# A change to a kernel

A Trainium2 kernel in raw Bass for eight cores. Each change is traced through the code before it is run; then its result is given, and at the end why.

## The inputs

From the reference program:

~~~python
D_MODEL = 1024
BATCH = 8
SEQ = 8192
DEPTH = 1
EPS = 1e-6
D_FF = 2816
A_WIDTH = 1024
A_GROUPS = 8
A_GROUP_DIM = A_WIDTH // A_GROUPS
A_CHUNK = 128
B_HEADS = 4
B_KEY_DIM = D_MODEL // 2
B_VAL_DIM = D_MODEL
B_HEAD_K = B_KEY_DIM // B_HEADS
B_HEAD_V = B_VAL_DIM // B_HEADS
B_GATE_RANK = 16
B_GATE_TAU = 16.0
B_CHUNK = 64
IN_SIZES = (A_WIDTH, A_WIDTH,
            B_KEY_DIM, B_KEY_DIM,
            B_VAL_DIM, B_VAL_DIM,
            B_GATE_RANK,
            2 * D_MODEL)
D_IN = sum(IN_SIZES)
kernel_name = "hybrid_gmlp_gla_macaron_block"
def setup_inputs(seed: int = 0) -> dict:
    key = jax.random.key(seed)
    ks = iter(jax.random.split(key, 32))
    L = DEPTH
    def w(shape, fan_in):
        return jax.random.normal(next(ks), shape, jnp.float32) * fan_in ** -0.5
    def gain(shape):
        return 1.0 + 0.1 * jax.random.normal(next(ks), shape, jnp.float32)
    def small(shape, scale):
        return scale * jax.random.normal(next(ks), shape, jnp.float32)
    return {
        "x": jax.random.normal(next(ks), (BATCH, SEQ, D_MODEL), jnp.float32),
        "ffn1_norm": gain((L, D_MODEL)),
        "ffn1_w_in": w((L, D_MODEL, 2 * D_FF), D_MODEL),
        "ffn1_w_out": w((L, D_FF, D_MODEL), D_FF),
        "mix_norm": gain((L, D_MODEL)),
        "w_in": w((L, D_MODEL, D_IN), D_MODEL),
        "b_gate": small((L, 2 * D_MODEL), 0.1),
        "a_ln_gain": gain((L, A_WIDTH)),
        "a_ln_bias": small((L, A_WIDTH), 0.02),
        "a_w_s": w((L, A_GROUPS, A_CHUNK, A_CHUNK), A_CHUNK),
        "a_b_s": gain((L, A_GROUPS, A_CHUNK)),
        "b_w_alpha": w((L, B_GATE_RANK, B_KEY_DIM), B_GATE_RANK),
        "b_b_alpha": small((L, B_KEY_DIM), 0.5),
        "b_head_norm": gain((L, B_HEADS, B_HEAD_V)),
        "w_proj_a": w((L, A_WIDTH, D_MODEL), A_WIDTH),
        "w_proj_b": w((L, B_VAL_DIM, D_MODEL), B_VAL_DIM),
        "w_o": w((L, D_MODEL, D_MODEL), D_MODEL),
        "ffn2_norm": gain((L, D_MODEL)),
        "ffn2_w_in": w((L, D_MODEL, 2 * D_FF), D_MODEL),
        "ffn2_w_out": w((L, D_FF, D_MODEL), D_FF),
        "final_norm": gain((D_MODEL,)),
    }
~~~

## The kernel

This version passes the check below. Parts that the changes do not touch are left out, as marked.

~~~python
import numpy as np
from contextlib import ExitStack
import concourse.bass as bass
import concourse.mybir as mybir
from concourse.bass_utils import run_bass_kernel_spmd
F32 = mybir.dt.float32
BF16 = mybir.dt.bfloat16
AF = mybir.ActivationFunctionType
ALU = mybir.AluOpType
AX = mybir.AxisListType
D = 1024
DFF = 2816
NF = DFF // 128
T = 512
SEQ = 8192
EPS = 1e-6
QSCALE = 128 ** -0.5
NRING = 4
PAD = 128
C_U, C_VA, C_Q, C_K, C_VB, C_R, C_ALR, C_G = 0, 1024, 2048, 2560, 3072, 4096, 5120, 5136
MW_NAMES = ["k", "q", "vb0", "vb1", "va0", "va1", "r0", "r1", "u0", "u1",
            "g0", "p0", "g1", "p1", "g2", "p2", "g3", "p3", "wo0", "wo1"]
MW = {n: i for i, n in enumerate(MW_NAMES)}
TAB_SET = {"exp": "natural_log_exp_and_others", "silu": "silu_and_others", "gelu": "gelu_and_others"}
SHARED = {
# ... lines 26 to 31 stand in the diff
    "s_decay": ("dec_exp", "dec_ln", "e1", "e2"),
    "s_norm": ("sq0", "ln0", "rstd0", "end_square", "end_ln", "end_rstd"),
    "p_pow": ("rs_mean", "rs_pow", "var_eps", "ln_pow", "ss_pow"),
    "t_first": ("in_a", "in_b", "row_a", "sum0", "ws_sum"),
    "t_decay": ("alr_mm", "dec_mm"),
    "t_end": ("end_mm", "end_sum"),
    "t_attn": ("sc_mm", "kv_mm", "o_mm", "kt_mm", "ogt_mm"),
    "t_gate": ("g_mm", "pa_mm", "pb_mm"),
}
SEMAPHORE = {name: group for group, names in SHARED.items() for name in names}
class Signals:
    def __init__(self, nc, es, known):
        self.nc, self.es, self.known = nc, es, known
        self.sems, self.count, self.found = {}, {}, {}
    def sem(self, name):
        if name not in self.sems:
            self.sems[name] = self.es.enter_context(self.nc.semaphore(name))
            self.count[name] = 0
        return self.sems[name]
    def up(self, name, *key):
        group = SEMAPHORE.get(name, name)
        s = self.sem(group)
        self.count[group] += 1
        self.found[(name,) + key] = (group, self.count[group])
        return s, 1
    def dma(self, name, *key):
        s = self.sem(name)
        self.count[name] += 16
# ... lines 60 to 63 left out
    def at(self, name, *key):
        if self.known is None:
            return self.sem("counting"), 1
        name, value = self.known[(name,) + key]
        return self.sem(name), value
    def put(self, key, what):
        self.found[key] = what
    def get(self, *key):
        return 0 if self.known is None else self.known[key]
def write_program(nc, es, S, n_pass):
# ... lines 74 to 88 left out
    bs_d = dram_in("bs_bc", (128, 1024))
    hg_d = dram_in("hg_bc", (128, 1024))
    wal_d = dram_in("wal4", (128, 512))
    umask_d = dram_in("umask", (128, 128))
    y_d = nc.dram_tensor("y", [n_pass, 4, 128, 2 * T], F32, kind="ExternalOutput").ap()
    w_scr = {k: nc.dram_tensor("s_" + k, [v.shape[0], 128, v.shape[2] + PAD], BF16, kind="Internal").ap()
             for k, v in w_src.items()}
    def sb(name, shape, dt):
        return es.enter_context(nc.sbuf_tensor("sb_" + name, list(shape), dt))
    X = [sb(f"x{i}", (128, 8, T), F32) for i in range(3)]
    H = [sb(f"h{i}", (128, 8, T), BF16) for i in range(2)]
    Bt = sb("Bt", (128, NF, T), BF16)
    uT = sb("uT", (128, 8, T), BF16)
    mt = sb("mt", (128, 8, T), BF16)
    vbm = sb("vbm", (128, 8, 512), BF16)
    ogT = sb("ogT", (128, 4, 8, 128), BF16)
    kptm = sb("kptm", (128, 4, 4, 128), BF16)
    EE = sb("EE", (128, 8192), BF16)
    ring = sb("ring", (128, NRING, 4096), BF16)
    ta = sb("ta", (128, 4, T), F32)
    tq = sb("tq", (128, 2, T), F32)
    acc = sb("acc", (128, T), F32)
    rstd = sb("rstd", (128, T), F32)
    tabA = sb("tabA", (128, 8, 128), F32)
    Tst = sb("Tst", (128, 4, 256), F32)
    hgB = sb("hgB", (128, 1024), F32)
    WsTm = sb("WsTm", (128, 8, 128), BF16)
# ... lines 116 to 121 stand in the diff
    smask = sb("smask", (128, T), BF16)
    cols = sb("cols", (128, 96), F32)
    small = sb("small", (128, 176), F32)
    rq = sb("rq", (128, 80), F32)
    ps = [es.enter_context(nc.psum_tensor(f"ps{b}", [128, 512], F32)) for b in range(8)]
    CN = {"F1": 0, "MX": 8, "F2": 16, "FIN": 24}
    CN_BG, CN_LG, CN_LB, CN_BA = 32, 64, 72, 80
    eps_c = cols[:, 60:61]
    one_c = cols[:, 61:62]
    bgh = small[:, 0:16]
    negh = small[:, 16:32]
    dcol = small[:, 32:48]
    nba = small[:, 48:52]
    def bn6(s):
        return small[:, 56 + 24 * s:68 + 24 * s]
    def mv(s):
        return small[:, 68 + 24 * s:70 + 24 * s]
    def ss(s):
        return small[:, 72 + 24 * s:76 + 24 * s]
    Gf = Bt[:].rearrange("p c n -> p (c n)").bitcast(F32)
    EEf = EE[:].bitcast(F32)
    def Gv(s, half):
        return Gf[:, s * 1024 + half * 512:s * 1024 + half * 512 + 512]
    def G2(s):
        return Gf[:, s * 1024:s * 1024 + 1024]
    def E1(h):
        return EEf[:, 1024 * h:1024 * h + 512]
# ... lines 149 to 162 left out
    def tok(s):
        return slice(s * 128, (s + 1) * 128)
# ... lines 165 to 173 left out
    rs0 = [rstd[:], Tst[:, 0:2, :].rearrange("p h n -> p (h n)"), Tst[:, 2:4, :].rearrange("p h n -> p (h n)")]
# ... lines 175 to 198 left out
    def tensor_program(e):
        held = [None] * 8
        turn = [0]
        def bank(mm, key, freed):
            b = turn[0] % 8
            turn[0] += 1
            if held[b]:
                e.wait_ge(*S.at(*held[b]))
            held[b] = freed
            S.put(("bank", mm) + key, b)
            return b
# ... lines 210 to 219 left out
        def col(i):
            return slice(i * 128, i * 128 + 128)
# ... lines 222 to 242 left out
        def in_unit(blk, j):
            u = ("F1A", "f1i", j)
            W = weights(u) if j > 1 else wview(u, 8, 512)
            if j == 0:
                e.wait_ge(*S.at("raw_h", blk, 7))
            for jj in range(2):
                c = 2 * j + jj
                b = bank("in_a", (blk, c), ("in_scaled", blk, c))
                rows(ps[b][:], W, col(jj), lambda kc: Hx[blk][:, kc, :]).then_inc(*S.up("in_a", blk, c))
                b = bank("in_b", (blk, c), ("in_gated", blk, c))
                rows(ps[b][:], W, col(2 + jj), lambda kc: Hx[blk][:, kc, :]).then_inc(*S.up("in_b", blk, c))
            unit_done(u, "in_b", blk, 2 * j + 1)
        def row_a(m, blk):
            u = ("F1A", "f1o", m)
            W = weights(u)
            b = bank("row_a", (blk, m), ("row_a_out", blk, m))
            for kc in range(NF):
                if m == 0 and kc in (0, 14, 18, 20, 21):
                    e.wait_ge(*S.at("in_gated", blk, {0: 13, 14: 17, 18: 19, 20: 20, 21: 21}[kc]))
                ins = e.matmul(ps[b][:], W[:, kc, :], hid[blk][kc], start=kc == 0, stop=kc == NF - 1)
            ins.then_inc(*S.up("row_a", blk, m))
            unit_done(u, "row_a", blk, m)
        def ws_sums(part):
            for half in range(2):
                if part == 0:
                    wsb.append(bank("ws_sum", (half,), ("tabA",)))
                e.wait_ge(*S.at("ws_part", part))
                ins = e.matmul(ps[wsb[half]][:], ones_b[:], hi_st[:, half * 512:half * 512 + 512],
# ... lines 271 to 287 stand in the diff
            e.wait_ge(*S.at("q_dec", p, 3))
            for h in range(4):
                ins = e.matmul(ps[b][:, col(h)], kp(h)[:, tok(s)], qo(h)[:, tok(s)])
            ins.then_inc(*S.up("sc_mm", p, s))
        def k_transposed(p, s):
            b = bank("kt_mm", (p, s), ("kt", p, s))
            e.wait_ge(*S.at("k_dec", p, 3))
            if p == 0:
                e.wait_ge(*S.at("ident"))
            for h in range(4):
                ins = e.transpose(ps[b][:].bitcast(BF16)[:, 128 * h:128 * h + 128], kp(h)[:, tok(s)], ident[:])
            ins.then_inc(*S.up("kt_mm", p, s))
        def o_transposed(p, s):
            b = bank("ogt_mm", (p, s), ("og_t", p, s))
            e.wait_ge(*S.at("og", p, s, 3))
            for g in range(8):
                ins = e.transpose(ps[b][:].bitcast(BF16)[:, 128 * g:128 * g + 128], og(s % 2)[:, 128 * g:128 * g + 128],
                                  ident[:])
            ins.then_inc(*S.up("ogt_mm", p, s))
        def kv(p, s):
            e.wait_ge(*S.at("kt", p, s))
            for hp in range(2):
                b = bank("kv_mm", (p, s, hp), ("t_new", p, s, 2 * hp + 1))
                e.wait_ge(*S.at("vb", p, s, hp))
                for h in (2 * hp, 2 * hp + 1):
                    o = (h % 2) * 256
                    ins = e.matmul(ps[b][:, o:o + 256], kptm[:, h, s, :], vbm[:, 2 * s + hp, o:o + 256])
                ins.then_inc(*S.up("kv_mm", p, s, hp))
# ... lines 316 to 336 left out
        def mixer(p, hi):
# ... lines 338 to 385 left out
                rows(ps[b][:], W, col(m % 4), lambda kc: H[hi][:, kc, :]).then_inc(*S.up("u_mm", p, m))
                unit_done(u, "u_mm", p, m)
                if m == 1:
                    o_transposed(p, 3)
            for m in range(8):
                j, jj = divmod(m, 2)
                ug, up_ = (p, "mw", MW[f"g{j}"]), (p, "mw", MW[f"p{j}"])
                W = weights(ug)
                for br in range(2):
                    b = bank("g_mm", (p, m, br), ("g_tanh", p, m, br))
                    rows(ps[b][:], W, col(2 * br + jj), lambda kc: H[hi][:, kc, :]).then_inc(*S.up("g_mm", p, m, br))
                unit_done(ug, "g_mm", p, m, 1)
                W = weights(up_)
                b = bank("pa_mm", (p, m), ("pa", p, m))
                for kc in range(8):
                    if m == 0 and kc in (0, 4, 6, 7):
                        e.wait_ge(*S.at("u", p, {0: 3, 4: 5, 6: 6, 7: 7}[kc]))
                    ins = e.matmul(ps[b][:], W[:, kc, col(jj)], uT[:, kc, :], start=kc == 0, stop=kc == 7)
                ins.then_inc(*S.up("pa_mm", p, m))
                b = bank("pb_mm", (p, m), ("pb", p, m))
                if m == 0:
                    for s in range(4):
                        e.wait_ge(*S.at("og_t", p, s))
                rows(ps[b][:], W, col(2 + jj), lambda kc: ogT[:, :, kc, :]).then_inc(*S.up("pb_mm", p, m))
                unit_done(up_, "pb_mm", p, m)
                if p == 0 and 3 <= m:
                    decay(1, 1, m - 3)
# ... lines 413 to 420 stand in the diff
                W = weights(u)
                b = bank("wo_mm", (p, m), ("x_mix", p, m))
                for kc in range(8):
                    if m == 0 and kc in (0, 6, 7) or m == 1 and kc == 0:
                        e.wait_ge(*S.at("merged", p, {0: 5, 6: 6, 7: 7}[kc]))
                    ins = e.matmul(ps[b][:], W[:, kc, col(m % 4)], mt[:, kc, :], start=kc == 0, stop=kc == 7)
                ins.then_inc(*S.up("wo_mm", p, m))
                unit_done(u, "wo_mm", p, m)
        def ffn_in(f, blk, hi, tag, kind, cs):
            for c in cs:
                j, jj = divmod(c, 2)
                u = (tag, kind, j)
                W = weights(u)
                if c == 0:
                    e.wait_ge(*S.at("norm_h", f, blk, 7))
                b = bank("fa_mm", (f, blk, c), ("silu", f, blk, c))
                rows(ps[b][:], W, col(jj), lambda kc: H[hi][:, kc, :]).then_inc(*S.up("fa_mm", f, blk, c))
                b = bank("fb_mm", (f, blk, c), ("gated", f, blk, c))
                rows(ps[b][:], W, col(2 + jj), lambda kc: H[hi][:, kc, :]).then_inc(*S.up("fb_mm", f, blk, c))
                unit_done(u, "fb_mm", f, blk, c)
        def ffn_row(f, blk, tag, kind, m):
            u = (tag, kind, m)
            W = weights(u)
            b = bank("row_mm", (f, blk, m), ("x_ffn", f, blk, m))
            for kc in range(NF):
                if m == 0 and kc in (0, 14, 18, 20, 21):
                    e.wait_ge(*S.at("gated", f, blk, {0: 13, 14: 17, 18: 19, 20: 20, 21: 21}[kc]))
# ... lines 448 to 450 left out
        def ffn_out(f, blk, tag, kind, dec=None):
            for m in range(8):
                ffn_row(f, blk, tag, kind, m)
                if dec and 1 <= m <= 5:
                    decay(dec[0], dec[1], m - 1)
        e.wait_ge(*S.at("zero"))
        zb = bank("zero_mm", (), None)
        for _ in range(8):
            e.matmul(ps[zb][:], ring[:, 3, 0:128], ring[:, 3, 0:512])
        sums = bank("sum0", (), ("rstd0",))
        first_unit(0, 0)
        first_unit(1, 0)
        first_unit(0, 1)
        wsb = []
        for blk, j in [(1, 1), (0, 2), (2, 0), (2, 1), (1, 2), (2, 2)]:
            in_unit(blk, j)
        for j in range(3, 11):
            for blk in range(3):
                in_unit(blk, j)
        for m in range(6):
            for blk in range(3):
                row_a(m, blk)
            if 2 <= m <= 4:
                ws_sums(m - 2)
        row_a(6, 0)
        row_a(7, 0)
        row_a(6, 1)
# ... lines 478 to 488 stand in the diff
            if p == 0:
                mix_out(0)
                hp = 1
            elif p == 1:
                ffn_in("F2", 0, 1 - hp, p, "f2i", range(1))
                mix_out(1)
                ffn_in("F2", 0, 1 - hp, p, "f2i", range(1, NF))
                ffn_out("F2", 0, p, "f2o", (2, hp))
            elif p < LAST:
                ffn_in("F1", p + 1, 1 - hp, p, "f1i", range(1))
                mix_out(p)
                ffn_in("F1", p + 1, 1 - hp, p, "f1i", range(1, NF))
                ffn_out("F1", p + 1, p, "f1o")
                ffn_in("F2", p - 1, hp, p, "f2i", range(NF))
                ffn_out("F2", p - 1, p, "f2o", (p + 1, 1 - hp))
                hp = 1 - hp
            else:
                ffn_in("F2", p - 1, 1 - hp, p, "f2i", range(1))
                mix_out(p)
                ffn_in("F2", p - 1, 1 - hp, p, "f2i", range(1, NF))
                ffn_out("F2", p - 1, p, "f2o")
                ffn_in("F2", p, hp, "END", "f2i", range(NF))
                for m in range(4):
                    ffn_row("F2", p, "END", "f2o", m)
                for half in range(2):
                    tk = slice(half * 256, half * 256 + 256)
                    for m in range(4, 8):
# ... lines 516 to 518 left out
                        rows(ps[b][:, 0:256], W, slice(0, 128), lambda kc: Bt[:, kc, tk], NF).then_inc(
# ... lines 520 to 522 left out
                    e.matmul(ps[b][:, 0:256], ones_b[:], tq[:, half, :].bitcast(BF16)[:, 0:256]).then_inc(
                        *S.up("end_sum", half))
    def scalar_program(e):
# ... lines 526 to 541 left out
        def square(kind, blk, c, ready):
# ... lines 543 to 552 left out
            e.activation(out=tq[:, c % 2, :], in_=x[:, c, :], func=AF.Square).then_inc(
                *S.up("square", kind, blk, c))
        def silu_a(blk, c):
            tables("silu")
            i = S.get("tp", blk, c)
            e.wait_ge(*S.at("in_scaled", blk, c))
            e.activation(out=ta[:, i, :], in_=ta[:, i, :], func=AF.Silu).then_inc(*S.up("in_silu", blk, c))
        def decay_head(blk, h):
            t = temp("dec", (blk, h), ("scan", blk, h))
            tables("exp")
            e.wait_ge(*S.at("dec_mm", blk, h))
            e.activation(out=t, in_=ps[S.get("bank", "dec_mm", blk, h)][:], func=AF.Exp, scale=-1.0,
                         bias=nba[:, h:h + 1]).then_inc(*S.up("dec_exp", blk, h))
            e.wait_ge(*S.at("dec_exp", blk, h))
            e.activation(out=t, in_=t, func=AF.Ln, bias=one_c).then_inc(*S.up("dec_ln", blk, h))
        def decay_exp(blk, h):
            tables("exp")
            e.wait_ge(*S.at("scan", blk, h))
            e.activation(out=E1(h), in_=E2(h), func=AF.Exp, scale=-1.0 / 16.0).then_inc(*S.up("e1", blk, h))
            e.wait_ge(*S.at("e1", blk, h))
            e.activation(out=E2(h), in_=E2(h), func=AF.Exp, scale=1.0 / 16.0).then_inc(*S.up("e2", blk, h))
        def vb(p, s, half):
            e.wait_ge(*S.at("vb_mm", p, s, half))
            e.copy(out=vbm[:, 2 * s + half, :], in_=ps[S.get("bank", "vb_mm", p, s, half)][:]).then_inc(
                *S.up("vb", p, s, half))
        def k_copy(p, s):
            e.wait_ge(*S.at("kt_mm", p, s))
            e.copy(out=kptm[:, :, s, :], in_=ps[S.get("bank", "kt_mm", p, s)][:].bitcast(BF16)[:, 0:512].rearrange(
                "p (h n) -> p h n", h=4)).then_inc(*S.up("kt", p, s))
        def o_copy(p, s):
            e.wait_ge(*S.at("ogt_mm", p, s))
            e.copy(out=ogT[:, s, :, :], in_=ps[S.get("bank", "ogt_mm", p, s)][:].bitcast(BF16).rearrange(
                "p (g n) -> p g n", g=8)).then_inc(*S.up("og_t", p, s))
        def state(p, s):
            for h in range(4):
                e.wait_ge(*S.at("t_new", p, s, h))
                e.activation(out=Sbf(s + 1)[:, 256 * h:256 * h + 256], in_=Tst[:, h, :], func=AF.Copy,
                             scale=dcol[:, 4 * h + s:4 * h + s + 1]).then_inc(*S.up("sbf", p, s + 1, h))
        def va(p, s, half):
            tables("gelu")
            e.wait_ge(*S.at("va_mm", p, s, half))
            e.activation(out=Gv(s, half), in_=ps[S.get("bank", "va_mm", p, s, half)][:], func=AF.Gelu).then_inc(
                *S.up("va", p, s, half))
        def o_squares(p, s):
            for hp in range(2):
                e.wait_ge(*S.at("o_mm", p, s, hp))
                for h in (2 * hp, 2 * hp + 1):
                    t = temp("o_sq", (p, s, h), ("o_sq", p, s, h))
                    e.activation(out=t[:, 0:256], in_=ps[S.get("bank", "o_mm", p, s, hp)][:, (h % 2) * 256:(h % 2) * 256 + 256],
                                 func=AF.Square, accum_out=ss(s)[:, h:h + 1]).then_inc(*S.up("o_sq", p, s, h))
        def r_tanh(p, s, half):
# ... lines 604 to 606 left out
            e.activation(out=t, in_=ps[S.get("bank", "r_mm", p, s, half)][:], func=AF.Tanh, scale=0.5).then_inc(
                *S.up("r_tanh", p, s, half))
        def u_gelu(p, m):
# ... lines 610 to 612 left out
            e.activation(out=t, in_=ps[S.get("bank", "u_mm", p, m)][:], func=AF.Gelu).then_inc(*S.up("u_gelu", p, m))
        def g_tanh(p, m, br):
# ... lines 615 to 617 left out
            e.activation(out=t, in_=ps[S.get("bank", "g_mm", p, m, br)][:], func=AF.Tanh,
                         bias=bgh[:, 8 * br + m:8 * br + m + 1], scale=0.5).then_inc(*S.up("g_tanh", p, m, br))
        def silu(f, blk, c):
# ... lines 621 to 623 left out
            e.activation(out=t, in_=ps[S.get("bank", "fa_mm", f, blk, c)][:], func=AF.Silu).then_inc(
                *S.up("silu", f, blk, c))
        def norm_squares(kind, blk):
            for c in range(8):
                if kind == "F1":
                    ready = (f"x{buf(blk)}{c // 2}", blk)
                elif kind == "MX":
                    ready = ("row_a_out", blk, c) if blk < 3 else ("x_ffn", "F1", blk, c)
                elif kind == "F2":
# ... lines 633 to 645 left out
        e.activation(out=rstd[:], in_=ps[S.get("bank", "sum0")][:], func=AF.Ln, bias=eps_c, scale=1.0 / D).then_inc(
# ... lines 647 to 663 left out
        for blk, j in [(1, 1), (0, 2), (2, 0), (2, 1), (1, 2), (2, 2)] + \
# ... lines 665 to 670 left out
        for h in range(4):
            decay_head(0, h)
            decay_exp(0, h)
        for p in range(n_pass):
# ... lines 675 to 680 left out
            else:
                e.wait_ge(*S.at("t_zero"))
            e.wait_ge(*S.at("q_dec", p, 0))
            e.copy(out=Sbf(0), in_=Tst[:].rearrange("p h n -> p (h n)")).then_inc(*S.up("sbf", p, 0, 3))
# ... lines 685 to 688 left out
            vb(p, 1, 0)
            vb(p, 1, 1)
            k_copy(p, 2)
            k_copy(p, 3)
            state(p, 0)
            vb(p, 2, 0)
            vb(p, 2, 1)
            state(p, 1)
            vb(p, 3, 0)
            vb(p, 3, 1)
            state(p, 2)
            for s in range(4):
                va(p, s, 0)
                va(p, s, 1)
            for s in range(4):
                o_squares(p, s)
                r_tanh(p, s, 0)
                r_tanh(p, s, 1)
                if s > 0:
                    o_copy(p, s - 1)
            if p >= 2:
                fill = norm_squares("F1", p + 1) if not last else norm_squares("F2", p - 1)
            for m in range(8):
                u_gelu(p, m)
                if m == 1:
                    o_copy(p, 3)
                next(fill, None)
# ... lines 716 to 727 stand in the diff
                for c in range(1, NF):
                    silu("F2", 0, c)
                    if c == 1:
                        fill = norm_squares("MX", 2)
                    next(fill, None)
                    next(fill, None)
                nxt = 2
            elif not last:
                fill = norm_squares("F2", p - 1)
                for c in range(NF):
                    silu("F1", p + 1, c)
                    if c > 0:
                        next(fill, None)
                        next(fill, None)
                for _ in norm_squares("MX", p + 1):
                    pass
                for c in range(NF):
                    silu("F2", p - 1, c)
                nxt = p + 1
            else:
                fill = norm_squares("F2", p)
                silu("F2", p - 1, 0)
                for c in range(1, NF):
                    silu("F2", p - 1, c)
                    next(fill, None)
                    next(fill, None)
                for _ in norm_squares("FIN", p - 1):
# ... lines 755 to 760 left out
            for h in range(4):
                decay_head(nxt, h)
                decay_exp(nxt, h)
# ... lines 764 to 769 left out
        for half in range(2):
            tk = slice(half * 256, half * 256 + 256)
# ... lines 772 to 777 left out
            e.activation(out=rstd[:, tk], in_=ps[S.get("bank", "end_sum", half)][:, 0:256], func=AF.Ln, bias=eps_c,
# ... lines 779 to 781 left out
    def vector_program(e):
# ... lines 783 to 791 left out
        def sq_add(kind, blk, c):
# ... lines 793 to 795 left out
            e.tensor_tensor(out=acc[:], in0=acc[:], in1=tq[:, c % 2, :], op=ALU.add).then_inc(
                *S.up("sq_add", kind, blk, c))
        def sums_to_pool(kind, blk, t):
# ... lines 799 to 804 left out
            e.tensor_reduce(out=R[:, 0:16], in_=t.rearrange("p (t n) -> p t n", t=16), axis=AX.X,
                            op=ALU.add).then_inc(*S.up("rs_part", n))
# ... lines 807 to 811 left out
            e.tensor_reduce(out=rq[0:32, 64:80], in_=R[0:32, :].rearrange("p (q t) -> p t q", q=4), axis=AX.X,
                            op=ALU.add).then_inc(*S.up("rs_sum", kind, blk))
# ... lines 814 to 821 left out
        def norm(kind, blk, hi=None):
# ... lines 823 to 840 left out
            e.wait_ge(*S.at(*arrived))
            e.tensor_scalar(out=Hx[blk][:, c, :], in0=X[blk][:, c, :], scalar1=cols[:, c:c + 1], scalar2=None,
                            op0=ALU.mult).then_inc(*S.up("raw_h", blk, c))
        def cast_piece(j, c):
            e.wait_ge(*S.at(f"wf{c}", j))
            e.tensor_copy(out=ring[:, j, 512 * c:512 * c + 512], in_=EEf[:, 512 * c:512 * c + 512]).then_inc(
                *S.up("w_cast", j, c))
        def in_scale(blk, c):
            i = tp[0] % 4
            tp[0] += 1
            S.put(("tp", blk, c), i)
            e.wait_ge(*S.at("in_a", blk, c))
            e.tensor_tensor(out=ta[:, i, :], in0=ps[S.get("bank", "in_a", blk, c)][:], in1=rs0[blk],
                            op=ALU.mult).then_inc(*S.up("in_scaled", blk, c))
        def in_gate(blk, c):
            e.wait_ge(*S.at("in_silu", blk, c))
            e.wait_ge(*S.at("in_b", blk, c))
            e.tensor_tensor(out=hid[blk][c], in0=ps[S.get("bank", "in_b", blk, c)][:],
                            in1=ta[:, S.get("tp", blk, c), :], op=ALU.mult).then_inc(*S.up("in_gated", blk, c))
        def row_a(m, blk):
            i = tp[0] % 4
            tp[0] += 1
            e.wait_ge(*S.at("row_a", blk, m))
            e.tensor_tensor(out=ta[:, i, :], in0=ps[S.get("bank", "row_a", blk, m)][:], in1=rs0[blk],
                            op=ALU.mult).then_inc(*S.up("row_a_scaled", blk, m))
            e.wait_ge(*S.at("row_a_scaled", blk, m))
            e.scalar_tensor_tensor(out=X[blk][:, m, :], in0=ta[:, i, :], scalar=0.5, in1=X[blk][:, m, :],
# ... lines 868 to 874 stand in the diff
                                 op0=ALU.mult, op1=ALU.add).then_inc(*S.up("scan", blk, h))
        def chunk_decay(blk, h):
            e.wait_ge(*S.at("e1", blk, h))
            e.tensor_copy(out=dcol[:, 4 * h:4 * h + 4],
                          in_=E1(h).rearrange("p (s n) -> p s n", s=4)[:, :, 127]).then_inc(*S.up("dcol", blk, h))
        def x_row(done, mm, mmkey, dst):
            e.wait_ge(*S.at(mm, *mmkey))
            e.scalar_tensor_tensor(out=dst, in0=ps[S.get("bank", mm, *mmkey)][:], scalar=0.5, in1=dst,
                                   op0=ALU.mult, op1=ALU.add).then_inc(*S.up(*done))
        def gated(f, blk, c):
            e.wait_ge(*S.at("silu", f, blk, c))
            e.wait_ge(*S.at("fb_mm", f, blk, c))
            e.tensor_tensor(out=Bt[:, c, :], in0=ps[S.get("bank", "fb_mm", f, blk, c)][:],
                            in1=ta[:, S.get("ta", "f", f, blk, c), :], op=ALU.mult).then_inc(
                                *S.up("gated", f, blk, c))
        def score_mask(p, s):
            e.wait_ge(*S.at("sc_mm", p, s))
            e.tensor_tensor(out=scm(s).rearrange("p (h n) -> p h n", h=4),
                            in0=ps[S.get("bank", "sc_mm", p, s)][:].rearrange("p (h n) -> p h n", h=4),
                            in1=mask1[:].unsqueeze(1).to_broadcast([128, 4, 128]), op=ALU.mult).then_inc(
                                *S.up("scm", p, s))
        def state(p, s):
            for h in range(4):
                if h % 2 == 0:
                    e.wait_ge(*S.at("kv_mm", p, s, h // 2))
                e.wait_ge(*S.at("sbf", p, s, h if s else 3))
                sc = 1.0 if s == 0 else dcol[:, 4 * h + s - 1:4 * h + s]
                o = (h % 2) * 256
                e.scalar_tensor_tensor(out=Tst[:, h, :], in0=Tst[:, h, :], scalar=sc,
                                       in1=ps[S.get("bank", "kv_mm", p, s, h // 2)][:, o:o + 256],
                                       op0=ALU.mult, op1=ALU.add).then_inc(*S.up("t_new", p, s, h))
# ... lines 906 to 917 left out
        def r_gated(p, s, half):
# ... lines 919 to 921 left out
            e.scalar_tensor_tensor(out=Gv(s, half), in0=ta[:, S.get("ta", "r", p, s, half), :], scalar=1.0,
                                   in1=ps[S.get("bank", "r_mm", p, s, half)][:], op0=ALU.add,
                                   op1=ALU.mult).then_inc(*S.up("r_gated", p, s, half))
        def o_gated(p, s):
# ... lines 926 to 928 left out
            for h in range(4):
# ... lines 930 to 932 left out
                e.scalar_tensor_tensor(out=og(s % 2)[:, h * 256:h * 256 + 256],
                                       in0=ps[S.get("bank", "o_mm", p, s, h // 2)][:, o:o + 256],
                                       scalar=ss(s)[:, h:h + 1], in1=G2(s)[:, h * 256:h * 256 + 256],
                                       op0=ALU.mult, op1=ALU.mult).then_inc(*S.up("og", p, s, h))
        def spatial(p, m):
            e.wait_ge(*S.at("sp_mm", p, m))
            e.scalar_tensor_tensor(out=sp_t(m).rearrange("p (s n) -> p s n", s=4),
                                   in0=ps[S.get("bank", "sp_mm", p, m)][:].rearrange("p (s n) -> p s n", s=4),
                                   scalar=cols[:, CN_LG + m:CN_LG + m + 1],
                                   in1=tabA[:, m, :].unsqueeze(1).to_broadcast([128, 4, 128]),
                                   op0=ALU.mult, op1=ALU.add).then_inc(*S.up("sp", p, m))
        def u_gated(p, m):
            e.wait_ge(*S.at("u_gelu", p, m))
            e.wait_ge(*S.at("sp", p, m))
            e.tensor_tensor(out=uT[:, m, :], in0=ta[:, S.get("ta", "u", p, m), :], in1=sp_t(m),
                            op=ALU.mult).then_inc(*S.up("u", p, m))
        def branch(p, m, br):
            name, mm = ("pa", "pa_mm") if br == 0 else ("pb", "pb_mm")
            t = ta[:, S.get("ta", "g", p, m, br), :]
            e.wait_ge(*S.at("g_tanh", p, m, br))
            e.wait_ge(*S.at(mm, p, m))
            e.scalar_tensor_tensor(out=t, in0=t, scalar=1.0, in1=ps[S.get("bank", mm, p, m)][:], op0=ALU.add,
                                   op1=ALU.mult).then_inc(*S.up(name, p, m))
        def merge(p, m):
            e.wait_ge(*S.at("pa", p, m))
            e.wait_ge(*S.at("pb", p, m))
            e.tensor_tensor(out=mt[:, m, :], in0=ta[:, S.get("ta", "g", p, m, 0), :],
                            in1=ta[:, S.get("ta", "g", p, m, 1), :], op=ALU.add).then_inc(*S.up("merged", p, m))
# ... lines 961 to 1003 left out
        for blk, j in [(0, 2), (2, 0), (2, 1), (1, 2), (2, 2)] + [(blk, j) for j in range(3, 11) for blk in range(3)]:
# ... lines 1005 to 1007 left out
        def constants():
# ... lines 1009 to 1014 left out
            e.tensor_copy(out=wal4[:], in_=wal_st)
# ... lines 1016 to 1042 left out
            for g in range(8):
                ins = e.scalar_tensor_tensor(
                    out=tabA[:, g, :], in0=ps[S.get("bank", "ws_sum", g // 4)][:, (g % 4) * 128:(g % 4) * 128 + 128],
                    scalar=cols[:, CN_LB + g:CN_LB + g + 1], in1=tabA[:, g, :], op0=ALU.mult, op1=ALU.add)
# ... lines 1047 to 1049 left out
        for m in range(6):
            for blk in range(3):
                row_a(m, blk)
            next(made, None)
            if m > 0:
                sq_add("MX", 0, m)
        row_a(6, 0)
        sq_add("MX", 0, 6)
        row_a(7, 0)
        sq_add("MX", 0, 7)
        def rest(kind, blk, hi):
            x = X[buf(blk)]
            sums_to_pool(kind, blk, rstd[:])
            yield
            scale_from_pool(kind, blk, rstd[:])
            e.wait_ge(*S.at("rstd", kind, blk))
            yield
            for c in range(8):
                e.scalar_tensor_tensor(out=H[hi][:, c, :], in0=x[:, c, :],
                                       scalar=cols[:, CN[kind] + c:CN[kind] + c + 1], in1=rstd[:], op0=ALU.mult,
                                       op1=ALU.mult).then_inc(*S.up("norm_h", kind, blk, c))
            yield
        fill[0] = rest("MX", 0, 0)
        step()
        row_a(6, 1)
        step()
        step()
        row_a(6, 2)
        row_a(7, 1)
# ... lines 1079 to 1090 stand in the diff
        chunk_decay(0, 3)
        hp = 0
        for p in range(n_pass):
            early, last = p < 2, p == LAST
            if p == 0:
                fill[0] = norm("MX", 1, 1)
            elif p == 1:
                fill[0] = norm("F2", 0, 1 - hp)
            for h in range(4):
                e.wait_ge(*S.at("k_mm", p, h))
                e.wait_ge(*S.at("e2", p, h))
                e.tensor_tensor(out=kp(h), in0=ps[S.get("bank", "k_mm", p, h)][:], in1=E2(h), op=ALU.mult).then_inc(
                    *S.up("k_dec", p, h))
                step()
            for h in range(4):
                e.wait_ge(*S.at("q_mm", p, h))
                e.scalar_tensor_tensor(out=qo(h), in0=ps[S.get("bank", "q_mm", p, h)][:], scalar=QSCALE, in1=E1(h),
                                       op0=ALU.mult, op1=ALU.mult).then_inc(*S.up("q_dec", p, h))
                step()
            step(2)
            score_mask(p, 0)
            score_mask(p, 1)
            step(2)
            state(p, 0)
            score_mask(p, 2)
            step(2)
            state(p, 1)
            score_mask(p, 3)
            step(2)
            state(p, 2)
            step()
            ln_stats(p, 0)
            state(p, 3)
            ln_apply(p, 0)
            for s in range(1, 4):
                step(2)
                ln_stats(p, s)
                ln_apply(p, s)
            flush()
            for s in range(4):
                r_gated(p, s, 0)
                r_gated(p, s, 1)
                o_gated(p, s)
            if p >= 2:
                fill[0] = norm("F1", p + 1, 1 - hp) if not last else norm("F2", p - 1, 1 - hp)
            for m in range(8):
                spatial(p, m)
                u_gated(p, m)
                step()
# ... lines 1140 to 1157 stand in the diff
            if p == 1:
                gated("F2", 0, 0)
                mix_rows(1)
                fill[0] = norm("MX", 2, hp)
                for c in range(1, NF):
                    gated("F2", 0, c)
                    step(2)
                flush()
                prev, nxt, hn = 0, 2, hp
            elif not last:
                gated("F1", p + 1, 0)
                mix_rows(p)
                fill[0] = norm("F2", p - 1, hp)
                for c in range(1, NF):
                    gated("F1", p + 1, c)
                    step(2)
                flush()
                fill[0] = norm("MX", p + 1, 1 - hp)
                for m in range(8):
                    x_row(("x_ffn", "F1", p + 1, m), "row_mm", ("F1", p + 1, m), X[buf(p + 1)][:, m, :])
                    if m > 0:
                        step()
                for c in range(NF):
                    gated("F2", p - 1, c)
                    step(2)
                flush()
                prev, nxt = p - 1, p + 1
# ... lines 1185 to 1204 left out
            for m in range(8):
# ... lines 1206 to 1208 left out
                if 2 <= m <= 5:
                    scan(nxt, m - 2)
                    chunk_decay(nxt, m - 2)
# ... lines 1212 to 1217 left out
        for half in range(2):
            tk = slice(half * 256, half * 256 + 256)
            for m in range(4, 8):
                e.wait_ge(*S.at("end_mm", half, m))
                e.scalar_tensor_tensor(out=x[:, m, tk], in0=ps[S.get("bank", "end_mm", half, m)][:, 0:256], scalar=0.5,
                                       in1=x[:, m, tk], op0=ALU.mult, op1=ALU.add).then_inc(*S.up("x_end", half, m))
# ... lines 1224 to 1226 left out
        for half in range(2):
            tk = slice(half * 256, half * 256 + 256)
# ... lines 1229 to 1232 left out
    def end_add(e, half, m):
        tk = slice(half * 256, half * 256 + 256)
        t = ta[:, S.get("ta", "end", half, m), 0:256]
# ... lines 1236 to 1240 left out
        if m < 7:
            e.tensor_tensor(out=acc[:, tk], in0=acc[:, tk], in1=t, op=ALU.add).then_inc(*S.up("end_add", half, m))
        else:
            ins = e.tensor_tensor(out=tq[:, half, :].bitcast(BF16)[:, 0:256], in0=acc[:, tk], in1=t, op=ALU.add)
            ins.then_inc(*S.up("end_add", half, 7))
            S.same(("end_sq", half), ("end_add", half, 7))
    def gpsimd_program(e):
# ... lines 1248 to 1272 left out
        def row_scale(kind, blk):
            r = rq[0:32, 64:80]
            e.wait_ge(*S.at("rs_sum", kind, blk))
            e.tensor_scalar(out=r, in0=r, scalar1=1.0 / D, scalar2=EPS, op0=ALU.mult, op1=ALU.add).then_inc(
# ... lines 1277 to 1279 left out
        def inv_sqrt(ap, add, n, ready, done):
            e.wait_ge(*S.at(*ready))
            e.tensor_scalar(out=ap, in0=ap, scalar1=add, scalar2=None, op0=ALU.add).then_inc(*S.up("var_eps", *done))
# ... lines 1283 to 1293 left out
        for m in range(6):
            if 15 + m < 19:
                e.wait_ge(*S.at("row_a", 2, m))
                cast_load(15 + m)
            convert(1, "row_a", 2, m)
        row_scale("MX", 0)
        convert(1, "row_a", 2, 6)
        convert(1, "dec_mm", 0, 3)
        for p in range(n_pass):
# ... lines 1303 to 1305 left out
            elif p == 1:
# ... lines 1307 to 1312 left out
            for h in range(4):
                e.wait_ge(*S.at("t_new", p, 3, h))
                e.tensor_scalar(out=Tst[:, h, :], in0=Tst[:, h, :], scalar1=dcol[:, 4 * h + 3:4 * h + 4], scalar2=1.0,
# ... lines 1316 to 1331 left out
            elif p > 1 and not last:
# ... lines 1333 to 1335 left out
            elif last:
# ... lines 1337 to 1339 left out
    def sync_program(e):
# ... lines 1341 to 1352 left out
        def load_to(*upto):
            while at_[0] <= place[upto]:
# ... lines 1355 to 1362 left out
                if u[1:] not in seen:
                    seen.add(u[1:])
# ... lines 1365 to 1424 left out
        for half in range(2):
            tk = slice(half * 256, half * 256 + 256)
# ... lines 1427 to 1430 left out
        for blk in range(LAST - 3, LAST):
# ... lines 1432 to 1459 left out
def make_in_maps(inputs, n_tok=SEQ, n_cores=8):
# ... lines 1461 to 1475 left out
    bs = np.ascontiguousarray(np.broadcast_to(f("a_b_s")[0].reshape(1, 1024), (128, 1024)))
# ... lines 1477 to 1489 left out
    for name in MW_NAMES:
        if name in starts:
            mix.append(_tiles(win, starts[name] + ar(512)))
        elif name[0] == "g":
# ... lines 1494 to 1496 left out
        elif name[0] == "p":
# ... lines 1498 to 1504 left out
    shared = {
# ... lines 1506 to 1512 left out
        "cols": cols, "wst": wst, "bs_bc": bs, "hg_bc": hg, "wal4": wal.reshape(128, 512),
# ... lines 1514 to 1536 left out
~~~

## The check

Each version is built for the chip and then run in the instruction-level simulator with its race detector on. The run must end, and the outputs must be finite and agree with the reference within bounds. A version can fail by a data race, a semaphore race, a deadlock, NaN or inf, wrong values, a read of memory that it has not written, or a refusal by the build. The simulator fills memory that was never written with NaN and refuses most reads of bytes that still belong to an earlier tile. The race detector takes semaphore waits and drains, with what follows from them, as order. Queue order serves between TensorE's matmuls and transposes, except in the row-tile case below; on another engine it does not order a compute instruction's write after an earlier compute instruction's read, whatever the distance. It also counts as data races, when nothing orders them, two engines on one PSUM bank and 32-partition quadrant, reads included; two matmuls from different row tiles of one tiling mode into one bank and quadrant; and two Pool instructions in which different Q7 cores both read or both write the same 16 partitions, the cores being counted from each operand's start partition. A wait on an engine's compute instruction covers its earlier compute instructions. Most reads of SBUF or PSUM bytes last written under another tensor's name are refused, padding included.

## Change 1, to the kernel above

~~~diff
--- before.py
+++ after.py
@@ -26,6 +26,7 @@
     "v_setup": ("zero", "negh", "smask_1", "wm", "ws_part", "hgB", "nba", "tabA", "t_zero", "ident"),
     "v_norm": ("sums_read", "rs_part", "rs_moved", "rs_sum", "rs_spread", "rstd"),
     "v_first": ("in_scaled", "in_gated", "row_a_scaled", "row_a_out"),
+    "v_alr": ("alr4", "alr2", "alr1", "alr"),
     "v_ln": ("bn", "mv", "ln"),
     "v_merge": ("pa", "pb", "merged"),
     "v_end": ("x_end", "end_add", "end_h"),
@@ -116,6 +117,7 @@
     wal4 = sb("wal4", (128, 512), BF16)
     walr = sb("walr", (128, 8, 32), BF16)
     alr = sb("alr", (128, T), BF16)
+    alr4 = tq[:, 0, :]
     mask1 = sb("mask1", (128, 128), BF16)
     ones_b = sb("ones_b", (128, 128), BF16)
     ident = sb("ident", (128, 128), BF16)
@@ -271,17 +273,20 @@
                                start=part == 0, stop=part == 2)
             ins.then_inc(*S.up("ws_sum", part))
         def decay_alr(blk, hi):
-            b = bank("alr_mm", (blk,), ("alr", blk))
+            b = bank("alr_mm", (blk,), ("alr4", blk))
             e.wait_ge(*S.at("norm_h", "MX", blk, 7))
             for kc in range(8):
                 j = kc % 4
                 ins = e.matmul(ps[b][32 * j:32 * j + 32, :], walr[:, kc, :], H[hi][:, kc, :],
                                start=kc < 4, stop=kc >= 4, tile_position=(0, 32 * j))
             ins.then_inc(*S.up("alr_mm", blk))
-        def decay_head(blk, h):
-            b = bank("dec_mm", (blk, h), ("dec_exp", blk, h))
+        def decay_heads(blk):
+            bs = [bank("dec_mm", (blk, h), ("dec_exp", blk, h)) for h in range(4)]
             e.wait_ge(*S.at("alr", blk))
-            e.matmul(ps[b][:], wal4[:, h * 128:h * 128 + 128], alr[:]).then_inc(*S.up("dec_mm", blk, h))
+            for h in range(4):
+                rw = slice(32 * h, 32 * h + 32)
+                ins = e.matmul(ps[bs[h]][:], wal4[rw, h * 128:h * 128 + 128], alr[rw, :], tile_position=(32 * h, 0))
+                ins.then_inc(*S.up("dec_mm", blk, h))
         def scores(p, s):
             b = bank("sc_mm", (p, s), ("scm", p, s))
             e.wait_ge(*S.at("k_dec", p, 3))
@@ -413,8 +418,8 @@
         def decay(blk, hi, i):
             if i == 0:
                 decay_alr(blk, hi)
-            else:
-                decay_head(blk, i - 1)
+            elif i == 1:
+                decay_heads(blk)
         def mix_out(p):
             for m in range(8):
                 u = (p, "mw", MW[f"wo{m // 4}"])
@@ -478,11 +483,8 @@
         row_a(6, 2)
         row_a(7, 1)
         decay(0, 0, 0)
+        row_a(7, 2)
         decay(0, 0, 1)
-        decay(0, 0, 2)
-        row_a(7, 2)
-        decay(0, 0, 3)
-        decay(0, 0, 4)
         hp = 0
         for p in range(n_pass):
             mixer(p, hp)
@@ -716,12 +718,12 @@
             for m in range(8):
                 g_tanh(p, m, 0)
                 g_tanh(p, m, 1)
-                if p == 0 and m >= 5:
-                    decay_head(1, m - 5)
-                    decay_exp(1, m - 5)
+                if p == 0 and 5 <= m <= 6:
+                    for h in (2 * m - 10, 2 * m - 9):
+                        decay_head(1, h)
+                    for h in (2 * m - 10, 2 * m - 9):
+                        decay_exp(1, h)
             if p == 0:
-                decay_head(1, 3)
-                decay_exp(1, 3)
                 continue
             if p == 1:
                 silu("F2", 0, 0)
@@ -868,7 +870,18 @@
                                    op0=ALU.mult, op1=ALU.add).then_inc(*S.up("row_a_out", blk, m))
         def alr_copy(blk):
             e.wait_ge(*S.at("alr_mm", blk))
-            e.tensor_copy(out=alr[:], in_=ps[S.get("bank", "alr_mm", blk)][:]).then_inc(*S.up("alr", blk))
+            e.tensor_copy(out=alr4, in_=ps[S.get("bank", "alr_mm", blk)][:]).then_inc(*S.up("alr4", blk))
+            e.wait_ge(*S.at("alr4", blk))
+            e.tensor_tensor(out=alr4[0:32, :], in0=alr4[0:32, :], in1=alr4[32:64, :], op=ALU.add)
+            e.tensor_tensor(out=alr4[64:96, :], in0=alr4[64:96, :], in1=alr4[96:128, :], op=ALU.add).then_inc(
+                *S.up("alr2", blk))
+            e.wait_ge(*S.at("alr2", blk))
+            e.tensor_tensor(out=alr[0:32, :], in0=alr4[0:32, :], in1=alr4[64:96, :], op=ALU.add).then_inc(
+                *S.up("alr1", blk))
+            e.wait_ge(*S.at("alr1", blk))
+            for h in range(1, 4):
+                ins = e.tensor_copy(out=alr[32 * h:32 * h + 32, :], in_=alr[0:32, :])
+            ins.then_inc(*S.up("alr", blk))
         def scan(blk, h):
             e.wait_ge(*S.at("dec_ln", blk, h))
             e.tensor_tensor_scan(out=E2(h), data0=smask[:], data1=ta[:, S.get("ta", "dec", blk, h), :], initial=0.0,
@@ -1079,12 +1092,12 @@
         for _ in made:
             pass
         alr_copy(0)
+        row_a(7, 2)
+        e.memset(Tst[:].rearrange("p h n -> p (h n)"), 0.0).then_inc(*S.up("t_zero"))
         scan(0, 0)
         chunk_decay(0, 0)
         scan(0, 1)
         chunk_decay(0, 1)
-        row_a(7, 2)
-        e.memset(Tst[:].rearrange("p h n -> p (h n)"), 0.0).then_inc(*S.up("t_zero"))
         scan(0, 2)
         chunk_decay(0, 2)
         scan(0, 3)
@@ -1140,18 +1153,18 @@
             for m in range(8):
                 branch(p, m, 0)
                 step(2)
+                if p == 0 and 5 <= m <= 6:
+                    for h in (2 * m - 10, 2 * m - 9):
+                        scan(1, h)
+                    for h in (2 * m - 10, 2 * m - 9):
+                        chunk_decay(1, h)
                 branch(p, m, 1)
                 merge(p, m)
                 step(2)
                 if p == 0 and m == 3:
                     alr_copy(1)
-                if p == 0 and m >= 5:
-                    scan(1, m - 5)
-                    chunk_decay(1, m - 5)
             flush()
             if p == 0:
-                scan(1, 3)
-                chunk_decay(1, 3)
                 mix_rows(0)
                 hp = 1
                 continue
~~~

### Trace

1. The hunks, in order.
- SHARED gains `"v_alr": ("alr4", "alr2", "alr1", "alr")`, one semaphore replacing the single `alr`.
- `alr4 = tq[:, 0, :]` is a view of the F32 square buffer.
- TensorE: the alr bank is freed by `alr4`; four K=128 matmuls become four K=32 row tiles at `(32 * h, 0)` in four banks.
- `decay` issues all heads at i == 1.
- At the start `row_a(7, 2)` moves between alr and heads.
- ScalarE, p == 0: heads go in pairs at m = 5 and 6.
- `alr_copy`: copy, two cross-partition adds, a third add, three copies.
- VectorE: `row_a(7, 2)` and the Tst memset precede the scans, and the p == 0 scans go in pairs before `branch(p, m, 1)`.

2. Semaphore counts. All four names are raised on VectorE only. Block 0 gives alr4=1, alr2=2, alr1=3, alr=4; block 1 gives 5 to 8; block 15 ends at 64. Each wait names the exact count just issued. The first add has no increment, but the wait on `alr2` is on a later instruction of the same engine and covers it. The number of semaphores is unchanged.

3. Does `alr4` collide with squares in tq? Block 0: `square("MX", 0, 6)` wrote slot 0, and `sq_add("MX", 0, 6)` read it. VectorE then runs `e.wait_ge(*S.at("rstd", kind, blk))` inside `rest`, stepped before `alr_copy(0)`; that wait is on a later VectorE instruction, so the old read is complete. The next ScalarE squares follow `decay_head(0, h)`, whose wait on dec_mm descends from TensorE's wait on `alr`. Block 1: `flush()` ends norm MX 1 before `alr_copy(1)`, and F2 squares follow decay_head(1, h). Later blocks have the same shape in the printed ScalarE order. The bytes keep the name tq, so no foreign-name read arises.

4. Are the row tiles legal and numerically right? `wal4[rw, ...]` and `alr[rw, :]` both start at 32h, matching the tile position, and the output covers 128 partitions of its own bank. `turn[0] % 8` gives four consecutive, distinct banks, so different row tiles do not share one. The old contraction needed the same weights in every 32-row group, since its partials came from kc = j and j+4; the construction of wal is left out. Summing in fp32, rounding once and using one group preserves the product. The Trainium skill's TensorE page says matmuls finish in program order, tiled ones included, so the ordered t_decay counts hold.

5. Start banks. Going back from dec0: row_a(7,2), alr, row_a(7,1), (6,2), (6,1), (7,0), (6,0), (5,2). Thus dec0 to dec3 wait for row_a_out of (5,2), (6,0), (7,0) and (6,1), all earlier than `alr_copy(0)`. VectorE's `row_a(7, 2)` waits for a matmul issued before decay_heads. No cycle appears.

6. Does `row_a(7, 2)` now share a ta slot with a decay temp? If tp starts at 0, 66 in_scale uses plus 24 rows make it index 89, slot 1. ScalarE runs head 0, then `decay_exp(0, 0)`, which waits for scan(0, 0), issued after row_a(7,2) on VectorE. Heads 1 to 3 are therefore ordered. Only head 0 is free of that wait; the body of temp is left out, and a ring starting at 0 gives it slot 0, last used by row_a(7,1), which precedes `alr_copy(0)`. The memset of Tst follows row_a's own wait on row_a_scaled, which closes its read of rs0.

7. p == 0, m = 4: decay_heads takes banks last held by g_tanh(3,1), pa(3), pb(3) and alr4(1). All are available once `alr_copy(1)` runs. At m = 6, g0, g1, pa and pb wait for dec_exp(1,0) to (1,3). Heads 2 and 3 need only g_tanh(6,·), issued before pa. On a four-slot temp ring, g5 holds 2 and 3, heads 0 and 1 take 0 and 1, g6 takes 2 and 3 after merge(5), and heads 2 and 3 take 0 and 1 after the scans. VectorE scans 0 and 1 precede merge(5), and ScalarE reaches those heads before g6. The pairs advance.

8. Middle blocks: bank order is row0, row1, alr, row2, dec0..3, row3. dec0..3 wait for holders from the last FFN input chunks; row5 waits for alr4 and row7 for dec_exp 0. ScalarE runs heads one by one, and scans start at m = 2. The line calling alr_copy there is left out, but the heads stand where the first old head stood.

9. The new VectorE operands. `e.tensor_tensor(out=alr4[0:32, :], in0=alr4[0:32, :], in1=alr4[32:64, :], ...)` has two SBUF inputs starting at partitions 0 and 32. The second add has 64 and 96, the third 0 and 64. Is this allowed? The Trainium skill's VectorE page says the compiler back end compares the start partitions of the SBUF inputs of `tensor_tensor` and refuses the instruction, NCC_IBIR297, when they differ. Neither input is in PSUM, so no exemption applies: the first copy moved the data to SBUF. All three adds meet the refusal.

10. Would they hang if they reached the engine? By that page's model, add 2's first input starts in quadrant 2 while the previous first SBUF input was in quadrant 0, so it is held until add 1 finishes. Adds 2 and 3 are followed by waits on their own increments. No exposed pair remains. The trailing copies have one input each; moving from partition 0 to 32h is not a two-input mismatch. The hang closes; the refusal does not depend on it.

11. Weighing: ordering, banks, slots and arithmetic close on the printed lines, apart from the left-out parts noted above, the temp body and the construction of wal among them. The certain schedule-independent objection is the three adds with differing start partitions. Forecast: the build should refuse the first of them. The remaining doubt is whether this build path applies that back-end check, because the instruction is encodable and its hang conditions are met safely.

Verdict before the run: the build refuses it (chance of passing: 36 in 100).

### Result

The version passed the check.

## Why change 1 passed

A near version deadlocked:

~~~text
DeadlockException: Deadlock detected!
simulate(): machine quiescent with 5 timeline(s) still parked — deadlock:
  Core 0: PE waits for ACT, ACT waits for PE.
  Core 0: PE is stuck at I-2831 (EventSemaphore, just before kernel.py:220): s_decay (Sem116) is 20 and must be >= 21. ACT I-37047 (Activation, kernel.py:566) would add 1, but comes 5 instructions after I-37042, where ACT is stuck; 235 more instructions would add to it.
  Core 0: ACT is stuck at I-37042 (EventSemaphore, just before kernel.py:620): t_gate (Sem140) is 25 and must be >= 26. PE I-2839 (Matmult, kernel.py:220) would add 1, but comes 8 instructions after I-2831, where PE is stuck; 486 more instructions would add to it.
[cut]
~~~

From that version to this one:

~~~diff
--- before.py
+++ after.py
@@ -719,10 +719,10 @@
                 g_tanh(p, m, 0)
                 g_tanh(p, m, 1)
-                if p == 0 and m >= 5:
-                    decay_head(1, m - 5)
-                    decay_exp(1, m - 5)
+                if p == 0 and 5 <= m <= 6:
+                    for h in (2 * m - 10, 2 * m - 9):
+                        decay_head(1, h)
+                    for h in (2 * m - 10, 2 * m - 9):
+                        decay_exp(1, h)
             if p == 0:
-                decay_head(1, 3)
-                decay_exp(1, 3)
                 continue
             if p == 1:
@@ -1093,10 +1093,10 @@
             pass
         alr_copy(0)
+        row_a(7, 2)
+        e.memset(Tst[:].rearrange("p h n -> p (h n)"), 0.0).then_inc(*S.up("t_zero"))
         scan(0, 0)
         chunk_decay(0, 0)
         scan(0, 1)
         chunk_decay(0, 1)
-        row_a(7, 2)
-        e.memset(Tst[:].rearrange("p h n -> p (h n)"), 0.0).then_inc(*S.up("t_zero"))
         scan(0, 2)
         chunk_decay(0, 2)
@@ -1154,4 +1154,9 @@
                 branch(p, m, 0)
                 step(2)
+                if p == 0 and 5 <= m <= 6:
+                    for h in (2 * m - 10, 2 * m - 9):
+                        scan(1, h)
+                    for h in (2 * m - 10, 2 * m - 9):
+                        chunk_decay(1, h)
                 branch(p, m, 1)
                 merge(p, m)
@@ -1159,11 +1164,6 @@
                 if p == 0 and m == 3:
                     alr_copy(1)
-                if p == 0 and m >= 5:
-                    scan(1, m - 5)
-                    chunk_decay(1, m - 5)
             flush()
             if p == 0:
-                scan(1, 3)
-                chunk_decay(1, 3)
                 mix_rows(0)
                 hp = 1
~~~

The deciding risk is block 1's four `dec_mm` banks. `decay_heads` takes all four at m = 4. Four gate banks at m = 5 follow, so at m = 6 g0, g1, pa and pb reuse them, each waiting for `dec_exp` of heads 0 to 3. The rule comes from the code: `bank` makes PE wait for the holder's `freed` signal.

In the near version ACT ran one head per m. `s_decay` ends block 0 at 16 and head 0 raises it to 20, so the missing 21 is `dec_exp` of head 1. `t_gate` is 24 after m = 5; 25 is the first g_mm of m = 6 and the missing 26 the second. PE wanted head 1's bank for that matmul, while ACT stood in `g_tanh(6, 1)` before head 1: a cycle.

Here `for h in (2 * m - 10, 2 * m - 9):` runs heads 0 and 1 at m = 5, before `g_tanh(6, 0)`. Heads 2 and 3 follow `g_tanh(6, 1)`, and only pa and pb need them. The paired scans are also necessary: `decay_exp(1, 1)` waits for `scan(1, 1)`, which the old Vector order put after `merge(6)`.

The trace in hindsight. Step 9 turned the forecast: "refuses the instruction, NCC_IBIR297, when they differ". The page does say that of the compiler back end, and the three adds do differ in start partition. It was assumed, not checked, that this build applies the test; the pass shows it did not refuse. The page speaks of the compiler back end, and the result shows only that the check's build and simulator did not refuse, so the two need not disagree. Step 11 was wrong to call the objection certain: its own remaining doubt, whether this build path applies the check, was the right one. Step 10's reading that the model's hang clause is not met holds on recount, also not run on a chip.

Step 7 was right and named the real risk: banks of m = 6 against `dec_exp`, heads 0 and 1 before g6, scans before merge(5). It deserved the weight given to step 9.

One place went unvisited: block 1 rewriting `alr` after block 0's matmuls read it. `e.wait_ge(*S.at("alr_mm", blk))` closes it, since PE issued those matmuls earlier and completes in order.

To carry over. When matmuls are batched to take several PSUM banks at once, count eight bank turns forward to find who reuses them, and check that the engine freeing each bank does so before it waits on that reuser's result. Treat a back-end refusal stated on a skill page as a risk, and not a certainty, until it is known that the build in question runs it.
